# Dilated attention: finer-grained hand-off of the last rotary key tile from GpSimd to the score matmuls

A Trainium2 kernel in raw Bass, reviewed for correctness before it was run.

## The reference

~~~python
import jax, jax.numpy as jnp
from jax import lax
import numpy as np
D_MODEL = 1024
BATCH = 1
SEQ = 256
DEPTH = 1
CHUNK = 64
HEAD_DIM = 64
N_HEADS_SB = 4
N_HEADS_CH = 8
CONV_CH = 256
CONV_WIDTH = 3
N_PREV_CHUNKS = 8
BAND = (N_PREV_CHUNKS + 1) * CHUNK
REL_CLIP = 128
Q_BLOCK = 128
D_SB = N_HEADS_SB * HEAD_DIM
D_CH = N_HEADS_CH * HEAD_DIM
D_MIX = D_SB + D_CH + CONV_CH
D_IN = 3 * D_SB + 3 * D_CH + 3 * CONV_CH
N_OUT_GROUPS = D_MIX // HEAD_DIM
D_FF = ((8 * D_MODEL // 3 + 255) // 256) * 256
EPS = 1e-6
def rmsnorm(x, w):
    xf = x.astype(jnp.float32)
    y = xf * lax.rsqrt(jnp.mean(xf * xf, axis=-1, keepdims=True) + EPS)
    return (y * w.astype(jnp.float32)).astype(x.dtype)
def group_rmsnorm(y, w):
    b, s, _ = y.shape
    yg = y.astype(jnp.float32).reshape(b, s, N_OUT_GROUPS, HEAD_DIM)
    yg = yg * lax.rsqrt(jnp.mean(yg * yg, axis=-1, keepdims=True) + EPS)
    return (yg.reshape(b, s, D_MIX) * w.astype(jnp.float32)).astype(y.dtype)
def to_heads(t):
    b, s, _ = t.shape
    return t.reshape(b, s, -1, HEAD_DIM).transpose(0, 2, 1, 3)
def from_heads(t):
    b, h, s, d = t.shape
    return t.transpose(0, 2, 1, 3).reshape(b, s, h * d)
def stick_breaking_attention(q, k, v):
    b, h, s, d = q.shape
    n = s // Q_BLOCK
    qb = (q.astype(jnp.float32) * (d ** -0.5)).reshape(b, h, n, Q_BLOCK, d)
    kb = k.astype(jnp.float32).reshape(b, h, n, Q_BLOCK, d)
    vb = v.astype(jnp.float32).reshape(b, h, n, Q_BLOCK, d)
    idx = jnp.arange(Q_BLOCK)
    after_mat = (idx[:, None] > idx[None, :]).astype(jnp.float32)
    diag_mask = idx[None, :] < idx[:, None]
    out = jnp.zeros((b, h, n, Q_BLOCK, d), jnp.float32)
    carry = jnp.zeros((b, h, n, Q_BLOCK), jnp.float32)
    for o in range(n):
        z = jnp.einsum('bhnqd,bhnkd->bhnqk', qb[:, :, o:], kb[:, :, :n - o])
        log_rest = jax.nn.log_sigmoid(-z)
        if o == 0:
            log_rest = jnp.where(diag_mask, log_rest, 0.0)
        after = jnp.einsum('bhnqj,js->bhnqs', log_rest, after_mat) + carry[:, :, o:, :, None]
        w = jnp.exp(jax.nn.log_sigmoid(z) + after)
        if o == 0:
            w = jnp.where(diag_mask, w, 0.0)
        out = out.at[:, :, o:].add(jnp.einsum('bhnqk,bhnkd->bhnqd', w, vb[:, :, :n - o]))
        carry = carry.at[:, :, o:].add(jnp.sum(log_rest, axis=-1))
    return out.reshape(b, h, s, d).astype(v.dtype)
def chunked_relpos_attention(q, k, v, rel_bias):
    b, h, s, d = q.shape
    nc = s // CHUNK
    pad = N_PREV_CHUNKS * CHUNK
    qc = (q.astype(jnp.float32) * (d ** -0.5)).reshape(b, h, nc, CHUNK, d)
    kpad = jnp.pad(k, ((0, 0), (0, 0), (pad, 0), (0, 0))).reshape(b, h, nc + N_PREV_CHUNKS, CHUNK, d)
    vpad = jnp.pad(v, ((0, 0), (0, 0), (pad, 0), (0, 0))).reshape(b, h, nc + N_PREV_CHUNKS, CHUNK, d)
    band_idx = jnp.arange(nc)[:, None] + jnp.arange(N_PREV_CHUNKS + 1)[None, :]
    kb = kpad[:, :, band_idx].reshape(b, h, nc, BAND, d).astype(jnp.float32)
    vb = vpad[:, :, band_idx].reshape(b, h, nc, BAND, d).astype(jnp.float32)
    scores = jnp.einsum('bhcqd,bhckd->bhcqk', qc, kb)
    p = jnp.arange(CHUNK)[:, None]
    m = jnp.arange(BAND)[None, :]
    rel = jnp.clip(N_PREV_CHUNKS * CHUNK + p - m, -REL_CLIP, REL_CLIP) + REL_CLIP
    bias = rel_bias.astype(jnp.float32)[:, rel]
    valid = jnp.repeat(band_idx >= N_PREV_CHUNKS, CHUNK, axis=1)
    scores = jnp.where(valid[None, None, :, None, :], scores + bias[None, :, None], -jnp.inf)
    probs = jax.nn.softmax(scores, axis=-1)
    out = jnp.einsum('bhcqk,bhckd->bhcqd', probs, vb)
    return out.reshape(b, h, s, d).astype(v.dtype)
def short_conv_mixer(gate_b, gate_c, xc, conv_w):
    hc = gate_c * xc
    y = lax.conv_general_dilated(
        hc, conv_w[:, None, :].astype(hc.dtype), window_strides=(1,),
        padding=[(CONV_WIDTH - 1, 0)], dimension_numbers=('NWC', 'WIO', 'NWC'),
        feature_group_count=CONV_CH)
    return gate_b * y
def swiglu(x, w_gate, w_up, w_down):
    return (jax.nn.silu(x @ w_gate) * (x @ w_up)) @ w_down
def first_inputs(seed: int = 0) -> dict:
    key = jax.random.key(seed)
    ks = jax.random.split(key, 14)
    f32 = jnp.float32
    def gain(k, n):
        return 1.0 + 0.02 * jax.random.normal(k, (DEPTH, n), f32)
    return {
        "x": jax.random.normal(ks[0], (BATCH, SEQ, D_MODEL), f32),
        "attn_norm_w": gain(ks[1], D_MODEL),
        "w_in": jax.random.normal(ks[2], (DEPTH, D_MODEL, D_IN), f32) * D_MODEL ** -0.5,
        "q_norm_w": gain(ks[3], HEAD_DIM),
        "k_norm_w": gain(ks[4], HEAD_DIM),
        "rel_bias": 0.1 * jax.random.normal(ks[5], (DEPTH, N_HEADS_CH, 2 * REL_CLIP + 1), f32),
        "conv_w": jax.random.normal(ks[6], (DEPTH, CONV_WIDTH, CONV_CH), f32) * CONV_WIDTH ** -0.5,
        "out_norm_w": gain(ks[7], D_MIX),
        "w_out": jax.random.normal(ks[8], (DEPTH, D_MIX, D_MODEL), f32) * D_MIX ** -0.5,
        "ffn_norm_w": gain(ks[9], D_MODEL),
        "w_gate": jax.random.normal(ks[10], (DEPTH, D_MODEL, D_FF), f32) * D_MODEL ** -0.5,
        "w_up": jax.random.normal(ks[11], (DEPTH, D_MODEL, D_FF), f32) * D_MODEL ** -0.5,
        "w_down": jax.random.normal(ks[12], (DEPTH, D_FF, D_MODEL), f32) * D_FF ** -0.5,
    }
def first_block(x, attn_norm_w, w_in, q_norm_w, k_norm_w, rel_bias, conv_w, out_norm_w,
              w_out, ffn_norm_w, w_gate, w_up, w_down):
    widths = [D_SB] * 3 + [D_CH] * 3 + [CONV_CH] * 3
    split_points = [int(v) for v in np.cumsum(widths)[:-1]]
    for l in range(DEPTH):
        h = rmsnorm(x, attn_norm_w[l])
        proj = h @ w_in[l]
        (q_a, k_a, v_a, q_b, k_b, v_b, g_b, g_c, x_c) = jnp.split(proj, split_points, axis=-1)
        y_sb = from_heads(stick_breaking_attention(to_heads(q_a), to_heads(k_a), to_heads(v_a)))
        qh = rmsnorm(to_heads(q_b), q_norm_w[l])
        kh = rmsnorm(to_heads(k_b), k_norm_w[l])
        y_ch = from_heads(chunked_relpos_attention(qh, kh, to_heads(v_b), rel_bias[l]))
        y_cv = short_conv_mixer(g_b, g_c, x_c, conv_w[l])
        y = group_rmsnorm(jnp.concatenate([y_sb, y_ch, y_cv], axis=-1), out_norm_w[l])
        x = x + y @ w_out[l]
        x = x + swiglu(rmsnorm(x, ffn_norm_w[l]), w_gate[l], w_up[l], w_down[l])
    return x
GMLP_WIDTH = 768
GMLP_GROUPS = 4
GMLP_GROUP_DIM = GMLP_WIDTH // GMLP_GROUPS
GMLP_CHUNK = 128
HEADS_PER_GROUP = 4
DILATED_GROUPS = ((128, 1), (512, 4), (2048, 16))
N_ATTN_GROUPS = 3
N_ATTN_HEADS = N_ATTN_GROUPS * HEADS_PER_GROUP
ATTN_WIDTH = N_ATTN_HEADS * HEAD_DIM
ATTN_OUT_WIDTH = HEADS_PER_GROUP * HEAD_DIM
ATTN_BLOCK = 128
ROPE_THETA = 500000.0
ROT_DIM = HEAD_DIM // 4
N_BRANCHES = 2
IN_WIDTH = 2 * GMLP_WIDTH + 3 * ATTN_WIDTH + N_BRANCHES * D_MODEL
D_FF_2 = 2816
def rms_norm(x, g):
    xf = x.astype(jnp.float32)
    y = xf * lax.rsqrt(jnp.mean(xf * xf, axis=-1, keepdims=True) + EPS)
    return (y * g.astype(jnp.float32)).astype(x.dtype)
def apply_partial_rope(t, cos, sin):
    half = ROT_DIM // 2
    rot = t[..., :ROT_DIM].astype(jnp.float32)
    t1, t2 = rot[..., :half], rot[..., half:]
    rotated = jnp.concatenate([t1 * cos - t2 * sin, t1 * sin + t2 * cos], axis=-1)
    return jnp.concatenate([rotated.astype(t.dtype), t[..., ROT_DIM:]], axis=-1)
def chunked_spatial_gating(z, norm_g, w_s, b_s):
    b, s, _ = z.shape
    u, v = z[..., :GMLP_WIDTH], z[..., GMLP_WIDTH:]
    v = rms_norm(v, norm_g)
    n_chunks = s // GMLP_CHUNK
    vg = v.reshape(b, n_chunks, GMLP_CHUNK, GMLP_GROUPS, GMLP_GROUP_DIM)
    causal = jnp.tril(jnp.ones((GMLP_CHUNK, GMLP_CHUNK), dtype=bool))
    w = jnp.where(causal[None], w_s, jnp.zeros_like(w_s))
    mixed = jnp.einsum('gts,bcsgd->bctgd', w, vg) + b_s.T[None, None, :, :, None]
    return u * mixed.reshape(b, s, GMLP_WIDTH)
def banded_window_attention(q, k, v, steps):
    n, l, h, dh = q.shape
    nb = -(-l // ATTN_BLOCK)
    pad = nb * ATTN_BLOCK - l
    def blocks(t):
        t = jnp.pad(t, ((0, 0), (0, pad), (0, 0), (0, 0)))
        return t.reshape(n, nb, ATTN_BLOCK, h, dh)
    def with_prev(t):
        prev = jnp.pad(t, ((0, 0), (1, 0), (0, 0), (0, 0), (0, 0)))[:, :-1]
        return jnp.concatenate([prev, t], axis=2)
    qb = blocks(q)
    kc = with_prev(blocks(k))
    vc = with_prev(blocks(v))
    scores = jnp.einsum('nbqhd,nbkhd->nbhqk', qb, kc,
                        preferred_element_type=jnp.float32) * (HEAD_DIM ** -0.5)
    qi = jnp.arange(ATTN_BLOCK)[:, None]
    ki = jnp.arange(2 * ATTN_BLOCK)[None, :]
    dist = ATTN_BLOCK + qi - ki
    band = (dist >= 0) & (dist <= steps)
    first_ok = (jnp.arange(nb)[:, None, None] > 0) | (ki[None] >= ATTN_BLOCK)
    valid = band[None] & first_ok
    scores = jnp.where(valid[None, :, None], scores, -jnp.inf)
    m = jnp.max(scores, axis=-1, keepdims=True)
    p = jnp.exp(scores - m)
    den = jnp.sum(p, axis=-1, keepdims=True)
    out = jnp.einsum('nbhqk,nbkhd->nbqhd', (p / den).astype(v.dtype), vc)
    lse = (m + jnp.log(den))[..., 0]
    lse = lse.transpose(0, 1, 3, 2).reshape(n, nb * ATTN_BLOCK, h)[:, :l]
    out = out.reshape(n, nb * ATTN_BLOCK, h, dh)[:, :l]
    return out, lse
def dilated_mixture_attention(q, k, v):
    b, s = q.shape[:2]
    outs, lses = [], []
    for g, (window, dil) in enumerate(DILATED_GROUPS):
        lo, hi = g * HEADS_PER_GROUP, (g + 1) * HEADS_PER_GROUP
        sub = s // dil
        def to_residue(t):
            t = t[:, :, lo:hi].reshape(b, sub, dil, HEADS_PER_GROUP, HEAD_DIM)
            return t.transpose(0, 2, 1, 3, 4).reshape(b * dil, sub, HEADS_PER_GROUP, HEAD_DIM)
        o, lse = banded_window_attention(to_residue(q), to_residue(k), to_residue(v), window // dil)
        o = o.reshape(b, dil, sub, HEADS_PER_GROUP, HEAD_DIM).transpose(0, 2, 1, 3, 4)
        lse = lse.reshape(b, dil, sub, HEADS_PER_GROUP).transpose(0, 2, 1, 3)
        outs.append(o.reshape(b, s, HEADS_PER_GROUP, HEAD_DIM))
        lses.append(lse.reshape(b, s, HEADS_PER_GROUP))
    o_all = jnp.stack(outs, axis=3)
    alpha = jax.nn.softmax(jnp.stack(lses, axis=-1), axis=-1)
    mixed = jnp.einsum('bshg,bshgd->bshd', alpha.astype(o_all.dtype), o_all)
    return mixed.reshape(b, s, ATTN_OUT_WIDTH)
def causal_depthwise_conv(a, w, bias):
    s = a.shape[1]
    a_pad = jnp.pad(a, ((0, 0), (CONV_WIDTH - 1, 0), (0, 0)))
    y = a_pad[:, 0:s] * w[0]
    for j in range(1, CONV_WIDTH):
        y = y + a_pad[:, j:j + s] * w[j]
    return y + bias
def second_inputs(seed: int = 0) -> dict:
    key = jax.random.key(seed)
    ks = jax.random.split(key, 16)
    f32 = jnp.float32
    nrm = lambda k, shape, scale: jax.random.normal(k, shape, f32) * scale
    return {
        "x": nrm(ks[0], (BATCH, SEQ, D_MODEL), 1.0),
        "positions": jnp.broadcast_to(jnp.arange(SEQ, dtype=jnp.int32), (BATCH, SEQ)),
        "mix_norm_g": 1.0 + nrm(ks[1], (DEPTH, D_MODEL), 0.02),
        "w_in": nrm(ks[2], (DEPTH, D_MODEL, IN_WIDTH), D_MODEL ** -0.5),
        "gmlp_norm_g": 1.0 + nrm(ks[3], (DEPTH, GMLP_WIDTH), 0.02),
        "w_spatial": nrm(ks[4], (DEPTH, GMLP_GROUPS, GMLP_CHUNK, GMLP_CHUNK), GMLP_CHUNK ** -0.5),
        "b_spatial": 1.0 + nrm(ks[5], (DEPTH, GMLP_GROUPS, GMLP_CHUNK), 0.1),
        "w_branch_a": nrm(ks[6], (DEPTH, GMLP_WIDTH, D_MODEL), GMLP_WIDTH ** -0.5),
        "w_branch_b": nrm(ks[7], (DEPTH, ATTN_OUT_WIDTH, D_MODEL), ATTN_OUT_WIDTH ** -0.5),
        "w_out": nrm(ks[8], (DEPTH, D_MODEL, D_MODEL), D_MODEL ** -0.5),
        "ffn_norm_g": 1.0 + nrm(ks[9], (DEPTH, D_MODEL), 0.02),
        "w_up": nrm(ks[10], (DEPTH, D_MODEL, 2 * D_FF_2), D_MODEL ** -0.5),
        "conv_w": nrm(ks[11], (DEPTH, CONV_WIDTH, D_FF_2), CONV_WIDTH ** -0.5),
        "conv_b": nrm(ks[12], (DEPTH, D_FF_2), 0.01),
        "w_down": nrm(ks[13], (DEPTH, D_FF_2, D_MODEL), D_FF_2 ** -0.5),
        "final_norm_g": 1.0 + nrm(ks[14], (D_MODEL,), 0.02),
    }
def second_block(x, positions, mix_norm_g, w_in, gmlp_norm_g, w_spatial, b_spatial,
              w_branch_a, w_branch_b, w_out, ffn_norm_g, w_up, conv_w, conv_b,
              w_down, final_norm_g):
    b, s, _ = x.shape
    inv_freq = ROPE_THETA ** (-jnp.arange(0, ROT_DIM, 2, dtype=jnp.float32) / ROT_DIM)
    ang = positions.astype(jnp.float32)[..., None] * inv_freq
    cos = jnp.cos(ang)[:, :, None, :]
    sin = jnp.sin(ang)[:, :, None, :]
    splits = [2 * GMLP_WIDTH, 2 * GMLP_WIDTH + ATTN_WIDTH,
              2 * GMLP_WIDTH + 2 * ATTN_WIDTH, 2 * GMLP_WIDTH + 3 * ATTN_WIDTH]
    for layer in range(DEPTH):
        h = rms_norm(x, mix_norm_g[layer])
        proj = h @ w_in[layer]
        z_a, q, k, v, gate_logits = jnp.split(proj, splits, axis=-1)
        y_a = chunked_spatial_gating(jax.nn.gelu(z_a, approximate=False),
                                     gmlp_norm_g[layer], w_spatial[layer], b_spatial[layer])
        q = apply_partial_rope(q.reshape(b, s, N_ATTN_HEADS, HEAD_DIM), cos, sin)
        k = apply_partial_rope(k.reshape(b, s, N_ATTN_HEADS, HEAD_DIM), cos, sin)
        v = v.reshape(b, s, N_ATTN_HEADS, HEAD_DIM)
        y_b = dilated_mixture_attention(q, k, v)
        gates = jax.nn.sigmoid(gate_logits.reshape(b, s, N_BRANCHES, D_MODEL))
        merged = gates[:, :, 0] * (y_a @ w_branch_a[layer]) + gates[:, :, 1] * (y_b @ w_branch_b[layer])
        x = x + merged @ w_out[layer]
        h2 = rms_norm(x, ffn_norm_g[layer])
        up = h2 @ w_up[layer]
        a, val = up[..., :D_FF_2], up[..., D_FF_2:]
        a = causal_depthwise_conv(a, conv_w[layer], conv_b[layer])
        x = x + (jax.nn.gelu(a, approximate=False) * val) @ w_down[layer]
    return rms_norm(x, final_norm_g)
def setup_inputs(seed=0):
    out = dict(first_inputs(seed))
    for name, value in second_inputs(seed + 1).items():
        if name != "x":
            out[name + "_2"] = value
    return out
def reference(
    x, attn_norm_w, w_in, q_norm_w, k_norm_w, rel_bias, conv_w, out_norm_w, w_out, ffn_norm_w,
    w_gate, w_up, w_down, positions_2, mix_norm_g_2, w_in_2, gmlp_norm_g_2, w_spatial_2,
    b_spatial_2, w_branch_a_2, w_branch_b_2, w_out_2, ffn_norm_g_2, w_up_2, conv_w_2, conv_b_2,
    w_down_2, final_norm_g_2,
):
    x = first_block(
        x, attn_norm_w, w_in, q_norm_w, k_norm_w, rel_bias, conv_w, out_norm_w, w_out,
        ffn_norm_w, w_gate, w_up, w_down,
    )
    return second_block(
        x, positions_2, mix_norm_g_2, w_in_2, gmlp_norm_g_2, w_spatial_2, b_spatial_2,
        w_branch_a_2, w_branch_b_2, w_out_2, ffn_norm_g_2, w_up_2, conv_w_2, conv_b_2, w_down_2,
        final_norm_g_2,
    )
_drawn_inputs = setup_inputs
def setup_inputs(seed=0):
    import zlib
    import numpy as np
    out = dict(_drawn_inputs(seed))
    spreads = {}
    factors = {'q_norm_w': 4.219,
     'k_norm_w': 5.337,
     'out_norm_w': 3.388,
     'ffn_norm_w': 4.665,
     'mix_norm_g_2': 7.198,
     'gmlp_norm_g_2': 27.676,
     'ffn_norm_g_2': 16.537,
     'conv_b_2': 47.222,
     'final_norm_g_2': 8.111,
     'b_spatial_2': 3.419}
    for name, (base, spread) in spreads.items():
        noise = np.random.default_rng([zlib.crc32(name.encode()), seed]).standard_normal(out[name].shape)
        drawn = base * np.exp(spread * noise) if base else spread * noise
        out[name] = __import__('jax').numpy.asarray(drawn.astype(out[name].dtype))
    for name, factor in factors.items():
        out[name] = (out[name] * factor).astype(out[name].dtype)
    return out
~~~

## The kernel before

This version passed the check below.

Parts that the change does not touch are left out, as marked.

~~~python
import concourse.bass as bass
from concourse import mybir
import numpy as np
F32 = mybir.dt.float32
F32R = mybir.dt.float32r
I32 = mybir.dt.int32
ALU = mybir.AluOpType
ACT = mybir.ActivationFunctionType
AX = mybir.AxisListType
D = 1024
FF = 2816
NF = FF // 128
KT = D // 128
EPS = 1e-6
BIG = 1.0e30
HOLD = 4
WARM = 9
LAST = 640
UNIT = 1024
XT = 264
GROUPS_1 = [(0, 512), (512, 256), (768, 512), (1280, 512), (1792, 512)]
CONV_COLS = [2560, 2816, 2688, 2944, 2304, 2432]
GROUPS_2 = [[(3072, 256), (768, 256)], [(3328, 512)], [(1024, 512)]]
QK_COLS = 1536
GATES_AHEAD = 3
MIX_ORDER = [0, 1, 2, 3, 6, 7, 4, 5]
GATE_COLS = 3840
V_ON, V_QK, V_CW, V_GG, V_C2, V_CB, V_N = 0, 8, 10, 16, 22, 88, 110
MAGIC = 1.5 * 2.0 ** 23
TWO_PI = 6.283185307179586
TP_HI = round(TWO_PI * 1024) / 1024
TP_LO = TWO_PI - TP_HI
PI_32 = 3.1415925
INV_FREQ = [1.0, 0.1939227432012558, 0.03760603070259094, 0.007292664609849453, 0.0014142135623842478,
            0.00027424818836152554, 5.3182957344688475e-05, 1.0313385246263351e-05]
TURNS = {8: -1.6105975943630455, 16: 2.3772461169130457, 24: -0.8939688666801969}
# ... lines 37 to 55 left out
def weight_units():
# ... lines 57 to 64 left out
    def ffn(gate, up, up0, down):
        for what, f in ffn_steps():
            if what == "up":
                groups(up, [(up0, 512)])
            elif what == "dn":
                units.append([(down, f, 0, D)])
            else:
# ... lines 72 to 90 left out
    for what, d in merge_steps():
        if what == "gate":
            for b in range(2):
                tiles("w_in_2", GATE_COLS + b * D + d * 128)
        elif what == "br":
            units.append([("w_branch_a_2", k, d * 128, 128) for k in range(6)]
                         + [("w_branch_b_2", k, d * 128, 128) for k in range(2)])
# ... lines 98 to 140 left out
CONV = 18
# ... lines 142 to 144 left out
GROUP_BANKS = [(0, 1), (2, 0), (1, 2)]
QK = 102
U_2 = 122
SWAP = [i + 8 if i < 8 else i - 8 if i < 16 else i for i in range(32)]
MERGE = 128
FFN_2 = 160
NU = 226
NR, NH, LA = 4, 7, 5
DL = [(p, t) for p in range(2) for t in (1, 0)]
# ... lines 154 to 167 left out
def two_block_program(nc, T, out):
# ... lines 169 to 182 left out
    M = Arena(16512)
# ... lines 184 to 201 left out
    first = at(xb_at, "first", [128, KT, XT + 512])
    last = at(xa_at, "last", [128, D])
    junk = at(xa_at + 4096, "junk", [128, D])
    gains = [M(f"gain{i}", [128, D]) for i in range(2)]
# ... lines 206 to 210 left out
    N = Arena(phase)
# ... lines 212 to 265 left out
    C = Arena(phase + 24 * 1024)
# ... lines 267 to 272 left out
    both = [at(xa_at + 2048 * i, f"both{i}", [128, 2, 256]) for i in range(2)]
    turned = [at(xa_at + 4096 + 2048 * i, f"turned{i}", [128, 2, 256]) for i in range(2)]
    kept = at(xa_at + 8192, "kept", [128, 2, 256])
    circle = at(xa_at + 10240, "circle", [128, 2, 256])
    spare = at(xa_at, "spare", [128, 2, 768])
    N = Arena(C.lo)
    qt = N("qt", [128, 6, 256])
    kt = N("kt", [128, 6, 256])
    angles = at((N.lo + 511) // 512 * 512, "angles", [128, 2, 2, 128])
    sc = [N(f"sc{i}", [128, 512]) for i in range(2)]
    pt = [N(f"pt{i}", [128, 512]) for i in range(2)]
    K = Arena(C.lo)
# ... lines 285 to 299 left out
    pb = [nc.alloc_psum_tensor(f"bank{i}", [128, 512], F32) for i in range(8)]
    def semaphore(name):
        return nc.alloc_semaphore(f"s_{name}")
    pe, act, dve, pool = [Steps(semaphore(n)) for n in ("pe", "act", "dve", "pool")]
    s_raw = [semaphore(f"raw{i}") for i in range(NR)]
    s_first = [semaphore(f"first{k}") for k in range(KT)]
    s_unit = {u: semaphore(f"unit{u}") for u in range(4, 8)}
    s_vec, s_x, s_bias, s_ws, s_bb, s_pos = [semaphore(n) for n in ("vec", "x", "bias", "ws", "bb", "pos")]
    s_row = [semaphore(f"row{i}") for i in range(2)]
    s_out = {(t, hf): semaphore(f"out{t}{hf}") for t in range(2) for hf in range(2)}
# ... lines 310 to 315 left out
    def sync(e):
# ... lines 317 to 356 left out
        c = out_cols(1, 0)
        e.dma_start(out[:, 1, c], last[:, c]).then_inc(s_out[1, 0], 16)
        w.wait_ge(s_out[0, 0], 16)
        w.wait_ge(s_out[0, 1], 16)
        w.wait_ge(s_out[1, 0], 16)
        w.wait_ge(s_out[1, 1], 16)
    def tensor(e):
# ... lines 364 to 424 left out
        def group_1(i, n):
# ... lines 426 to 429 left out
            for t in range(2):
                if i >= 2 and n == 0:
                    w.wait_ge(*act.of("group", i - 2, t))
                m = token_unit(u, width, n * (UNIT // width), (t,), xa_h, xa_l, banks)
# ... lines 434 to 538 left out
        def ch_probs(h):
            bank, s = 6 + h % 2, wk[h % 4]
            w.wait_ge(*act.of("ch exp", h, 0))
            if h == 0:
                w.wait_ge(*act.of("sb ln"))
            elif h == 1:
                w.wait_ge(*dve.of("sb scaled", 1))
            else:
# ... lines 547 to 550 left out
        def ch_out(n):
            b = n % 2
            if n == 2:
                w.wait_ge(*act.of("ch oT", 0))
            elif n == 3:
                w.wait_ge(*dve.of("ch y", 0))
            for k in range(2):
# ... lines 558 to 637 left out
        for k in range(KT - HOLD):
            u = OUT_1 + k
            w.wait_ge(*dve.of("lo", u))
            lh, ll, ready = mix_1(MIX_ORDER[k])
            w.wait_ge(*ready)
            for t in range(2):
                for hf in range(2):
                    if k == 0:
                        w.wait_ge(*(act.of("ch pT", 6 + hf) if t else dve.of("ch score", 6 + hf, 0)))
                    m = out_unit(u, t, hf, lh, ll, k == 0, False)
            m.then_inc(*pe.done("free", u))
            if k == 0:
                ch_back(1)
                ch_finish(0)
            elif k == 1:
                w.wait_ge(*dve.of("cv lo"))
                w.wait_ge(*dve.of("conv", 4))
                mm(pb[0][:, :], blk_r[:, :], cv_hl[0][:, :], True, False)
                mm(pb[0][:, :], blk_r[:, :], cv_hl[1][:, :], False, True).then_inc(*pe.done("cv sums"))
            elif k == 3:
                ch_finish(1)
        held_out(1, [OUT_1 + k for k in range(HOLD, KT)], lambda i: mix_1(MIX_ORDER[HOLD + i]),
                 lambda hf: dve.of("y", 3 + 2 * hf))
        def ffn(n, x, base, s_in, s_out, up_freed):
            g = gated[n]
            xh, xl = x[:, :, 0, :], x[:, :, 1, :]
            for t in range(2):
                for i in range(4):
                    u = base + i
                    if t == 0 and i == 3:
                        norm_transposes(s_in, 1, lambda hf: dve.of("T", s_in, 0, hf))
                    w.wait_ge(*dve.of("lo", u))
                    if i == 0:
                        w.wait_ge(*up_freed(t))
                    w.wait_ge(*dve.of("T", s_in, t, i // 2))
                    m = token_unit(u, 512, 2 * i, (t,), xh, xl, (0, 1))
                    if t == 1:
                        m.then_inc(*pe.done("free", u))
                    elif i == 3:
                        m.then_inc(*pe.done("up", n))
            for what, f, u in ffn_plan(base):
                bank = gate_bank(f)
                if what == "dn" and f < NF - HOLD:
                    w.wait_ge(*dve.of("lo", u))
                    w.wait_ge(*dve.of("hl", n, f))
                    for t in range(2):
                        for hf in range(2):
                            if f == 0:
                                w.wait_ge(*dve.of("res", s_in, t, hf))
                            m = out_unit(u, t, hf, g.hh[f % 6], g.hl[f % 6], f == 0, False)
                    m.then_inc(*pe.done("free", u))
                elif what != "dn":
                    w.wait_ge(*dve.of("lo", u))
                    if f < 2:
                        w.wait_ge(*dve.of("T", s_in, 1, f))
                    elif f < 4:
                        w.wait_ge(*act.of("uf", n, f - 2))
                    elif f < 6:
                        w.wait_ge(*dve.of("gate", n, 2 * (f - 4)))
                    else:
                        w.wait_ge(*dve.of("gate", n, f - 2))
                    if what == "gu":
                        feature_pair(u, (bank, bank + 1), x,
                                     dve.of("gate", n, 2 * (f - 4) + 1) if f < 6 else dve.of("up", n, f - 2))
                        continue
                    feature_unit(u, bank, x).then_inc(*pe.done("free", u))
                    if f == 0:
                        for i in range(2):
                            w.wait_ge(*act.of("ux", n, 1))
                            for j in range(2):
                                for t in range(2):
                                    c = j * 256 + t * 128
                                    m = tr(pb[i][:, c:c + 128], g.ux[t][:, (2 * i + j) * 128:(2 * i + j) * 128 + 128])
                            m.then_inc(*pe.done("upT", n, i))
        def down(n):
            g = gated[n]
            return lambda i: (g.hh[(NF - HOLD + i) % 6], g.hl[(NF - HOLD + i) % 6], dve.of("hl", n, NF - HOLD + i))
        ffn(1, xa, FFN_1, 1, 2, lambda t: dve.of("conv", 5) if t else act.of("cv ln"))
        held_out(2, range(FFN_1 + 62, FFN_1 + 66), down(1),
                 lambda hf: dve.of("up", 1, NF - 2) if hf else dve.of("gate", 1, NF - 2))
        def group_2(i, n, ts=(0, 1)):
            banks = GROUP_BANKS[i]
            u = GROUP_2[i] + n
            w.wait_ge(*dve.of("lo", u))
            for t in ts:
                if n == 0 and i == 1:
                    w.wait_ge(*(act.of("group 2", 0, 0) if t else dve.of("T", 2, 1, 0)))
                elif n == 0 and i == 2:
                    w.wait_ge(*(act.of("group 2", 1, 0) if t else act.of("group 2", 0, 1)))
                elif n == 0:
                    w.wait_ge(*(dve.of("up", 1, NF - 1) if t else dve.of("gate", 1, NF - 1)))
                if i == 0:
                    w.wait_ge(*dve.of("T", 2, t, n // 2))
                m = token_unit(u, 512, 2 * n, (t,), xb_h, xb_l, banks, i == 1)
            if ts != (0,):
                m.then_inc(*pe.done("free", u))
        def angle_transposes():
            w.wait_ge(*pool.of("angles by token"))
            w.wait_ge(*dve.of("res", 2, 0, 0))
            for j in range(2):
                for t in range(2):
                    o = j * 256 + t * 128
                    m = tr(pb[4][:, o:o + 128], angles[:, t, j, :])
            m.then_inc(*pe.done("circle"))
        def qk_pair(j):
            u = QK + 2 * j
            w.wait_ge(*dve.of("lo", u))
            if j < 2:
                w.wait_ge(*dve.of("res", 2, 1 - j, 1))
                w.wait_ge(*act.of("circle"))
                second = dve.of("res", 2, 1 - j, 1)
            else:
                w.wait_ge(*dve.of("qk", j - 2, 0))
                second = dve.of("qk", j - 2, 1)
            feature_pair(u, qk_banks(j), xb, second)
        def dl_scores(m):
            p, t = DL[m]
            if m == 0:
                w.wait_ge(*pool.of("turn", 5))
            for g in range(3):
                c = slice((0, 256, 384)[g], (256, 384, 512)[g])
                keys = slice(0, 256) if g == 0 else slice(t * 128, t * 128 + 128)
                for i in range(2):
                    r = slice(64 * i, 64 * i + 64)
                    if g == 0 and m > 0:
                        w.wait_ge(*dve.of("dl score", m - 1, i))
                    x = mm(pb[4 + 2 * i][:, c], qt[r, 2 * g + p, t * 128:t * 128 + 128], kt[r, 2 * g + p, keys], True, True)
                    if g == 2:
                        x.then_inc(*pe.done("dl score", m, i))
        def dl_probs(m):
            for i in range(2):
                bank = 5 + 2 * i
                w.wait_ge(*dve.of("dl prob", m, i))
                if m > 0:
                    w.wait_ge(*(dve.of("dl pT", m - 1, 1) if i else act.of("dl pT", m - 1, 0)))
                for b in range(4):
                    c = slice(b * 128, b * 128 + 128)
                    x = tr(pb[bank][:, c], sc[i][:, c])
                x.then_inc(*pe.done("dl T", m, i))
        def dl_out(m):
            p, t = DL[m]
            for b, (g, k) in enumerate(((0, 0), (0, 1), (1, t), (2, t))):
                for i in range(2):
                    w.wait_ge(*(dve.of("dl pT", m, 1) if i else act.of("dl pT", m, 0)))
                    c = (4 * g + 2 * p + i) * 64
                    x = mm(pb[3][64 * i:64 * i + 64, p * 256 + t * 128:p * 256 + t * 128 + 128], vtok[:, k, c:c + 64],
                           pt[i][:, b * 128:b * 128 + 128], b == 0, b == 3)
            x.then_inc(*pe.done("dl out", m))
        def token_mix_split(c):
            bank = 4 + c // 2
            w.wait_ge(*dve.of("dl score", 3, c // 4))
            for t in range(2):
                o = (c % 2) * 256 + t * 128
                for j in range(2):
                    c0 = c * 128 + 64 * j
                    mm(pb[bank][64 * j:64 * j + 64, o:o + 128], zv[:, t, c0:c0 + 64], ws[:, c0 // 192, :], True, True)
        def token_mix(i, cs):
            bank = 4 + i
            w.wait_ge(*(act.of("dl pT", 3, 0) if i == 1 else dve.of("dl score", 3, i // 2)))
            for c in cs:
                for t in range(2):
                    o = (c % 2) * 256 + t * 128
                    m = mm(pb[bank][:, o:o + 128], zv[:, t, c * 128:c * 128 + 128], ws[:, c * 128 // 192, :], True, True)
            m.then_inc(*pe.done("mixed", i))
        def u_unit(c, freed):
            w.wait_ge(*dve.of("lo", U_2 + c))
            w.wait_ge(*freed)
            feature_unit(U_2 + c, c % 3, xb).then_inc(*pe.done("free", U_2 + c))
        def u_pair(c, freed, second_free):
            w.wait_ge(*dve.of("lo", U_2 + c))
            w.wait_ge(*freed)
            feature_pair(U_2 + c, (c % 3, (c + 1) % 3), xb, second_free)
        for n in range(4):
            if n == 3:
                norm_transposes(2, 1, lambda hf: dve.of("T", 2, 0, hf))
                angle_transposes()
            group_2(0, n, (0,))
        for n in range(4):
            group_2(0, n, (1,))
        for j in range(6):
            qk_pair(j)
        group_2(1, 0)
        group_2(1, 1)
        dl_scores(0)
        group_2(1, 2)
        group_2(1, 3)
        dl_probs(0)
        dl_scores(1)
        group_2(2, 0)
        group_2(2, 1)
        group_2(2, 2)
        w.wait_ge(*act.of("group 2", 1, 1))
        w.wait_ge(*dve.of("T", 2, 1, 1))
        dl_out(0)
        dl_scores(2)
        dl_probs(1)
        group_2(2, 3)
        u_pair(0, act.of("group 2", 1, 1), act.of("group 2", 2, 0))
        dl_out(1)
        dl_scores(3)
        dl_probs(2)
        u_pair(2, act.of("group 2", 2, 1), dve.of("u", 0))
        dl_out(2)
        dl_probs(3)
        u_unit(4, dve.of("u", 1))
        dl_out(3)
        w.wait_ge(*pool.of("ws"))
        w.wait_ge(*dve.of("v norm", 1))
        token_mix_split(1)
        token_mix_split(4)
        token_mix(0, (0,))
        token_mix(1, (2, 3))
        token_mix(2, (5,))
        u_unit(5, dve.of("u", 2))
        for what, d, u in merge_plan():
            if what == "gate":
                w.wait_ge(*dve.of("lo", u))
                w.wait_ge(*(dve.of("gate sum", d - 1, 0) if d else dve.of("u", 3)))
                feature_pair(u, (0, 1), xb, dve.of("gate sum", d - 1, 1) if d else dve.of("u", 4))
            elif what == "br":
                h, l = whi[u % NH], wlo[u % NH]
                w.wait_ge(*dve.of("lo", u))
                w.wait_ge(*dve.of("token lo", 2))
                for k in range(KT):
                    b = k // 6
                    if k in (0, 6):
                        if d > 0:
                            w.wait_ge(*dve.of("branch", d - 1, b))
                        else:
                            w.wait_ge(*(dve.of("dl lo") if b else dve.of("u", 5)))
                    mm(pb[2 + b][:, :], h[:, k * 128:k * 128 + 128], flat(xa[:, k, :, :]), k in (0, 6), False)
                for k in range(KT):
                    m = mm(pb[2 + k // 6][:, 0:256], l[:, k * 128:k * 128 + 128], xa[:, k, 0, :], False, k in (5, 7))
                m.then_inc(*pe.done("free", u))
            elif d < KT - HOLD:
                w.wait_ge(*dve.of("lo", u))
                w.wait_ge(*dve.of("m lo", d))
# ... lines 875 to 893 left out
        for n, (bank, c0, c1) in enumerate(((6, 0, 512), (7, 512, 768), (0, 768, 1024))):
            for i in range(HOLD):
                u = FFN_2 + 62 + i
                lh, ll, ready = left(i)
                if n == 2 and i == 0:
                    w.wait_ge(*dve.of("gate", 2, NF - 1))
                m = mm3(pb[bank][:, 0:c1 - c0], lh[:, 128:256], ll[:, 128:256], whi[u % NH][:, c0:c1], wlo[u % NH][:, c0:c1],
                        n == 2 and i == 0, i == HOLD - 1)
            m.then_inc(*pe.done("end", n))
    def scalar(e):
# ... lines 904 to 1084 left out
        def squares(s, t):
            for hf in range(2):
                c = half_cols(hf)
                w.wait_ge(*dve.of("res", s, t, hf))
                if t == 1:
                    w.wait_ge(*pe.of("nT", s, 0, hf))
                elif s > 1:
                    w.wait_ge(*pe.of("nT", s - 1, 1, hf))
                op(xn[:, c], xres[:, t, c], ACT.Square, scale=1.0 / 32,
# ... lines 1094 to 1111 left out
        def ffn(n, base):
            g = gated[n]
            def high(f):
# ... lines 1115 to 1117 left out
                copy(g.hh[f % 6][:, :], g.hx[f % 2][:, :]).then_inc(*act.done("hh", n, f))
                if n == 1 and f == 12:
                    w.wait_ge(*pool.of("angles"))
                    for j, a in ((0, ang[:, 1, :]), (1, ang[:, 0, :])):
# ... lines 1122 to 1140 left out
            for what, f, u in ffn_plan(base):
# ... lines 1142 to 1153 left out
                if f == 4:
                    gated_2(3)
                    high(3)
                elif what == "g":
                    if f >= 2:
                        gated_2(f - 2)
# ... lines 1160 to 1198 left out
        def qk_high(j, h):
            w.wait_ge(*pe.of("free", QK + 2 * j + h))
            if j > 1:
                w.wait_ge(*pool.of("turn", j - 2))
            scaled = {"scale": -0.125} if j < 3 else {}
            copy(both[j % 2][:, h, :], pb[qk_banks(j)[h]][:, 256:512], **scaled).then_inc(*act.done("qk", j, h))
# ... lines 1205 to 1267 left out
        for what, d, u in merge_plan():
            if what == "gate":
                for b in range(2):
                    hi_to(u + b + LA)
                    if b == 0 and d == 1:
                        token_high(2)
                    if b == 0 and 1 <= d <= GATES_AHEAD:
                        squash(d - 1)
                    w.wait_ge(*pe.of("free", u + b))
# ... lines 1277 to 1279 left out
                    if (d, b) == (0, 0):
                        token_high(1)
            elif what == "br":
                hi_to(u + LA)
                if d + GATES_AHEAD < KT:
# ... lines 1285 to 1293 left out
                copy(mh[d % 6][:, :], mx[d % 2][:, :]).then_inc(*act.done("mh", d))
            elif d < KT - HOLD:
                hi_to(u + LA)
        norm(3, MERGE + 28, xb)
# ... lines 1298 to 1312 left out
        w.wait_ge(*pool.of("rstd", 4, 1))
        copy(last[:, LAST:D], last[:, LAST:D], scale=rstd[:, 1:2]).then_inc(*act.done("end", 1, 1))
        w.wait_ge(*act.of("end", 1, 1))
        c = out_cols(1, 1)
        e.dma_start(out[:, 1, c], last[:, c]).then_inc(s_out[1, 1], 16)
    def vector(e):
        w = Waits(e)
# ... lines 1320 to 1572 left out
        def ffn(n, base):
# ... lines 1574 to 1591 left out
            for what, f, u in ffn_plan(base):
# ... lines 1593 to 1603 left out
                if f == 4:
                    product(3)
                elif what == "g":
                    if f >= 2:
                        product(f - 2)
# ... lines 1609 to 1653 left out
        def qk_turn(j):
            x = flat(turned[j % 2][:, :, :])
            if j > 1:
                w.wait_ge(*pool.of("turn", j - 2))
            w.wait_ge(*dve.now())
            e.stream_shuffle(x, flat(both[j % 2][:, :, :]), SWAP).then_inc(*dve.done())
            w.wait_ge(*act.of("circle"))
            w.wait_ge(*dve.now())
            tt(turned[j % 2][:, :, :], turned[j % 2][:, :, :], circle[:, 1, :].unsqueeze(1).broadcast_to([128, 2, 256]),
               ALU.mult).then_inc(*dve.done("sine", j))
        def token_read(i):
# ... lines 1665 to 1721 left out
        for what, d, u in merge_plan():
            if what == "gate":
                for b in range(2):
                    lo_to(u + b + LA)
                    if (d, b) == (0, 1):
                        token_low(1)
                        token_product(2)
                    elif (d, b) == (1, 0):
                        token_low(2)
                    join(sg[d % 4][:, 256 * b:256 * b + 256], b, act.of("gate sum", d, b)).then_inc(*dve.done("gate sum", d, b))
            elif what == "br":
                x = mx[d % 2][:, :]
                lo_to(u + LA)
# ... lines 1735 to 1742 left out
                low(ml[d % 6][:, :], x, mh[d % 6][:, :]).then_inc(*dve.done("m lo", d))
            elif d < KT - HOLD:
                lo_to(u + LA)
        norm(3, MERGE + 28, 0, 2, xb)
# ... lines 1747 to 1755 left out
        for n, (bank, c0, c1) in enumerate(((6, 0, 512), (7, 512, 768), (0, 768, 1024))):
# ... lines 1757 to 1760 left out
            if n == 2:
                w.wait_ge(*pool.of("most"))
                e.tensor_tensor_reduce(junk[:, c], xres[:, 1, c], xres[:, 1, c], 1.0 / D, ss[:, 5:6], ALU.mult, ALU.add,
                                       mean[:, 1:2]).then_inc(*dve.done("total"))
            tt(last[:, c], xres[:, 1, c], gain[:, c], ALU.mult).then_inc(*dve.done("end weighted", 1, n))
        w.wait_ge(*dve.now())
        w.wait_ge(*pool.of("rstd", 4, 1))
        ts(last[:, 0:LAST], last[:, 0:LAST], rstd[:, 1:2], None, ALU.mult).then_inc(*dve.done("end", 1, 0))
    def gpsimd(e):
        w = Waits(e)
# ... lines 1771 to 1815 left out
            inv_sqrt(hst[:, n, 1, :], hst[:, n, 0, :], 16).then_inc(*pool.done("head root", n))
        for g in range(2):
            w.wait_ge(*dve.of("ch sum", g))
            ts(st[:, g, 0:8], st[:, g, 0:8], EPS, None, ALU.add).then_inc(*pool.done())
            w.wait_ge(*pool.now())
            inv_sqrt(st[:, g, 8:16], st[:, g, 0:8], 8).then_inc(*pool.done("ch root", g))
        def root(s, t):
            w.wait_ge(*act.of("sq", s, t, 1))
            ts(mean[:, t:t + 1], ss[:, 2 * t:2 * t + 1], ss[:, 2 * t + 1:2 * t + 2], EPS, ALU.add, ALU.add).then_inc(*pool.done())
            w.wait_ge(*pool.now())
            inv_sqrt(rstd[:, t:t + 1], mean[:, t:t + 1], 1).then_inc(*pool.done("rstd", s, t))
        root(1, 0)
        root(1, 1)
        w.wait_ge(s_ws, 16)
        w.wait_ge(*act.of("xn", 1))
        w.wait_ge(*dve.of("norm", 1, 1, 1))
        select(ws[:, :, :], [[0, 4], [1, 128]], ALU.is_ge, 0.0, 0, -1).then_inc(*pool.done("ws"))
        e.iota(dist_i[:, :], [[-1, 128]], base=0, channel_multiplier=1).then_inc(*pool.done())
        w.wait_ge(*pool.now())
        e.tensor_copy(dist[:, :], dist_i[:, :]).then_inc(*pool.done("dist"))
        e.memset(dmask[:, :, 0:2, :], 0.0).then_inc(*pool.done())
        for i, step in ((2, 2.0), (3, 8.0)):
            w.wait_ge(*(pool.of("dist") if i == 2 else pool.now()))
            ts(rnd[:, :], dist[:, :], 1.0 / step, MAGIC, ALU.mult, ALU.add).then_inc(*pool.done())
            w.wait_ge(*pool.now())
            ts(rnd[:, :], rnd[:, :], MAGIC, step, ALU.subtract, ALU.mult).then_inc(*pool.done())
            w.wait_ge(*pool.now())
            tt(rnd[:, :], rnd[:, :], dist[:, :], ALU.subtract).then_inc(*pool.done())
            w.wait_ge(*pool.now())
            ts(rnd[:, :], rnd[:, :], 0.0, -BIG, ALU.is_equal, ALU.mult).then_inc(*pool.done())
            w.wait_ge(*pool.now())
            for t in range(2):
                ts(dmask[:, t, i, :], rnd[:, :], BIG, None, ALU.add).then_inc(*pool.done())
        for t in range(2):
            for b in range(2):
                w.wait_ge(*pool.now())
                select(dmask[:, t, b, :], [[-1, 128]], ALU.is_ge, BIG, t - 128 * b, 2).then_inc(*pool.done())
                w.wait_ge(*pool.now())
                select(dmask[:, t, b, :], [[1, 128]], ALU.is_ge, BIG, 128 - t + 128 * b, -2).then_inc(*pool.done())
            w.wait_ge(*pool.now())
            select(dmask[:, t, 2:4, :], [[0, 2], [-1, 128]], ALU.is_ge, BIG, 0, 1).then_inc(
                *(pool.done("dmask") if t else pool.done()))
        r_, c_, h1, h0, m1, m0, big, small, n_, x_ = [ang[:, i, :] for i in range(10)]
        posf = ang[:, 10, 0:2]
        def step(o, a, s1, s2, op0, op1=None):
            w.wait_ge(*pool.now())
            ts(o, a, s1, s2, op0, op1).then_inc(*pool.done())
        def plus(o, a, b, op=ALU.add):
            w.wait_ge(*pool.now())
            tt(o, a, b, op).then_inc(*pool.done())
        def nearest(o, a, scale):
            step(o, a, scale, MAGIC, ALU.mult, ALU.add)
            step(o, o, MAGIC, None, ALU.subtract)
        def take(o, a, n, c):
            step(x_, n, -c, None, ALU.mult)
            plus(o, a, x_)
        w.wait_ge(s_pos, 16)
        e.tensor_copy(posf, pos_i[:, :]).then_inc(*pool.done())
        for i in range(8):
            step(r_[:, 2 * i:2 * i + 2], posf, float(INV_FREQ[i]), None, ALU.mult)
        nearest(h1, r_, 2.0 ** -16)
        take(c_, r_, h1, 65536.0)
        nearest(m1, c_, 1.0 / 256)
        take(m0, c_, m1, 256.0)
        step(h0, h1, 1.0, None, ALU.mult)
        nearest(h1, h0, 1.0 / 256)
        take(h0, h0, h1, 256.0)
        parts = ((m1, 8), (h0, 16), (h1, 24))
        step(big, m1, 0.0, None, ALU.mult)
        step(small, m1, 0.0, None, ALU.mult)
        for b, v in parts:
            hi, lo = split_angle(v)
            take(big, big, b, -hi)
            take(small, small, b, -lo)
        nearest(n_, big, 1.0 / TWO_PI)
        take(big, big, n_, TP_HI)
        take(small, small, n_, TP_LO)
        nearest(n_, m0, 1.0 / TWO_PI)
        take(m0, m0, n_, TP_HI)
        take(m0, m0, n_, TP_LO)
        plus(big, big, small)
        plus(r_, big, m0)
        nearest(n_, r_, 1.0 / TWO_PI)
        take(r_, r_, n_, TP_HI)
        take(r_, r_, n_, TP_LO)
        step(r_, r_, PI_32, -PI_32, ALU.min, ALU.max)
        step(c_, r_, 0.0, None, ALU.max)
        step(x_, r_, 0.0, None, ALU.min)
        plus(c_, x_, c_, ALU.subtract)
        w.wait_ge(*pool.now())
        ts(c_, c_, TWO_PI / 4, None, ALU.add).then_inc(*pool.done("angles"))
        e.memset(angles[:, :, 0, :], 1.0).then_inc(*pool.done())
        e.memset(angles[:, :, 1, :], 0.0).then_inc(*pool.done())
        w.wait_ge(*act.of("rope", 1))
        w.wait_ge(*pool.now())
        for t in range(2):
            cos, sin = [rope[:, t, j, :].unsqueeze(1).broadcast_to([128, 2, 8]) for j in range(2)]
            for i in range(2):
                o = slice(8 * i, 8 * i + 8)
                e.tensor_copy(by64(angles[:, t, 0, :])[:, :, o], cos).then_inc(*pool.done())
                m = ts(by64(angles[:, t, 1, :])[:, :, o], sin, 2.0 * i - 1.0, None, ALU.mult)
                m.then_inc(*(pool.done("angles by token") if t and i else pool.done()))
        root(2, 0)
        root(2, 1)
        for j in range(6):
            i = j % 3
            w.wait_ge(*act.of("circle"))
            w.wait_ge(*dve.of("qk", j, 1))
            w.wait_ge(*pool.now())
            tt(kept[:, :, :], both[j % 2][:, :, :], circle[:, 0, :].unsqueeze(1).broadcast_to([128, 2, 256]),
               ALU.mult).then_inc(*pool.done())
            w.wait_ge(*dve.of("sine", j))
            w.wait_ge(*pool.now())
            if j == 3:
                tt(kt[:, 0:2, :], kept[:, :, :], turned[1][:, :, :], ALU.add).then_inc(*pool.done("turn", j))
            else:
                dst = (qt if j < 3 else kt)[:, 2 * i:2 * i + 2, :]
                tt(dst.rearrange("p c (a i) -> p c a i", a=2), kept[:, :, :].rearrange("p c (i a) -> p c a i", a=2),
                   turned[j % 2][:, :, :].rearrange("p c (i a) -> p c a i", a=2), ALU.add).then_inc(*pool.done("turn", j))
        w.wait_ge(*act.of("v square", 1))
        ts(vst[:, 2:4], vst[:, 0:2], EPS, None, ALU.add).then_inc(*pool.done())
        w.wait_ge(*pool.now())
        inv_sqrt(vst[:, 4:6], vst[:, 2:4], 2).then_inc(*pool.done("v root"))
        root(3, 0)
        root(3, 1)
        root(4, 0)
        w.wait_ge(*act.of("sq", 4, 1, 1))
        ts(ss[:, 5:6], ss[:, 2:3], ss[:, 3:4], EPS, ALU.add, ALU.add).then_inc(*pool.done("most"))
        w.wait_ge(*dve.of("total"))
        inv_sqrt(rstd[:, 1:2], mean[:, 1:2], 1).then_inc(*pool.done("rstd", 4, 1))
    for program in (sync, tensor, scalar, vector, gpsimd):
        program(Count())
    for steps in (pe, act, dve, pool):
        steps.count, steps.counted = 0, True
    with nc.Block() as block:
        @block.sync
        def _(e):
            sync(e)
        @block.tensor
        def _(e):
            tensor(e)
        @block.scalar
        def _(e):
            scalar(e)
        @block.vector
        def _(e):
            vector(e)
        @block.gpsimd
        def _(e):
            gpsimd(e)
def host_layout(I):
    def tiles(v):
        return v.reshape(-1, 128).T
    units = weight_units()
    w = np.empty((len(units) // 2, 128, 2, UNIT), np.float32)
    for u, pieces in enumerate(units):
        c = 0
        for name, k, c0, n in pieces:
            m = I[name][0]
            w[u // 2, :, u % 2, c:c + n] = m[k * 128:k * 128 + 128, c0:c0 + n]
            c += n
    x = I["x"][0]
    i, j = np.arange(128)[:, None], np.arange(256)[None, :]
    rel = np.minimum(128 + i - j, 128) + 128
    taps1 = I["conv_w"][0].reshape(3, 2, 128).transpose(2, 1, 0).reshape(128, 6)
    taps2 = I["conv_w_2"][0].reshape(3, NF, 128).transpose(2, 1, 0).reshape(128, 3 * NF)
    qk = np.stack([np.tile(I[n][0], 2) for n in ("q_norm_w", "k_norm_w")], axis=1)
    first = np.zeros((KT, 128, XT + 512), np.float32)
    first[:, :, 0:256] = x.reshape(256, KT, 128).transpose(1, 2, 0)
    first[:, :, 256] = I["attn_norm_w"][0].reshape(KT, 128)
    first[:, :, XT:] = w[0:2].reshape(2, 128, 4, 512).transpose(0, 2, 1, 3).reshape(KT, 128, 512)
    vec = np.concatenate([tiles(I["out_norm_w"][0]), qk, taps1,
                          tiles(I["gmlp_norm_g_2"][0]), taps2, tiles(I["conv_b_2"][0])], axis=1)
    return {
        "first": first,
        "w": w[2:].reshape(len(units) // 2 - 2, 128, 2 * UNIT),
        "vec": vec,
        "x": x.reshape(2, 128, D).transpose(1, 0, 2),
        "bias": I["rel_bias"][0][:, rel].transpose(1, 0, 2),
        "ffn_norm_w": I["ffn_norm_w"],
        "mix_norm_g_2": I["mix_norm_g_2"],
        "ffn_norm_g_2": I["ffn_norm_g_2"],
        "final_norm_g_2": I["final_norm_g_2"].reshape(1, D),
        "ws": I["w_spatial_2"][0].transpose(2, 0, 1),
        "bb": np.repeat(I["b_spatial_2"][0], 192, axis=0).reshape(6, 128, 128).transpose(1, 0, 2),
        "pos": I["positions_2"].reshape(2, 128).T,
    }
def kernel(**inputs):
    import concourse.bacc as _bacc
    from concourse.bass_utils import run_bass_kernel_spmd as _run
    nc = _bacc.Bacc("TRN2", target_bir_lowering=False, num_devices=1)
    laid = host_layout({n: np.asarray(a) for n, a in inputs.items()})
    arrays, args = {}, {}
    for n, a in laid.items():
        a = np.ascontiguousarray(a)
        arrays[f"in_{n}_dram"] = a
        args[n] = nc.dram_tensor(f"in_{n}_dram", a.shape, mybir.dt.from_np(a.dtype), kind="ExternalInput").ap()
    out = nc.dram_tensor("out_0_dram", (128, 2, D), F32, kind="ExternalOutput").ap()
    two_block_program(nc, args, out)
    got = _run(nc, [arrays], core_ids=[0]).results[0]["out_0_dram"]
    return np.ascontiguousarray(got.transpose(1, 0, 2)).reshape(1, 256, D)
~~~

## The change

The score matmuls of the dilated attention used to wait until GpSimd had finished all six rotary turns, although only the third head group needs the last key pair. The change splits the sixth turn into one add per head pair, each with its own step "last turn", p. `dl_scores(0)` now starts after turn 4, and the tensor engine waits for the matching half of the last turn only before the third group. The first two groups' scores should then overlap the end of the rotary work.

~~~diff
--- before.py
+++ after.py
@@ -752,10 +752,12 @@
             feature_pair(u, qk_banks(j), xb, second)
         def dl_scores(m):
             p, t = DL[m]
             if m == 0:
-                w.wait_ge(*pool.of("turn", 5))
+                w.wait_ge(*pool.of("turn", 4))
             for g in range(3):
+                if g == 2 and t == 1:
+                    w.wait_ge(*pool.of("last turn", p))
                 c = slice((0, 256, 384)[g], (256, 384, 512)[g])
                 keys = slice(0, 256) if g == 0 else slice(t * 128, t * 128 + 128)
                 for i in range(2):
                     r = slice(64 * i, 64 * i + 64)
@@ -1927,8 +1929,12 @@
             w.wait_ge(*dve.of("sine", j))
             w.wait_ge(*pool.now())
             if j == 3:
                 tt(kt[:, 0:2, :], kept[:, :, :], turned[1][:, :, :], ALU.add).then_inc(*pool.done("turn", j))
+            elif j == 5:
+                for p in range(2):
+                    tt(kt[:, 4 + p, :].rearrange("p (a i) -> p a i", a=2), kept[:, p, :].rearrange("p (i a) -> p a i", a=2),
+                       turned[1][:, p, :].rearrange("p (i a) -> p a i", a=2), ALU.add).then_inc(*pool.done("last turn", p))
             else:
                 dst = (qt if j < 3 else kt)[:, 2 * i:2 * i + 2, :]
                 tt(dst.rearrange("p c (a i) -> p c a i", a=2), kept[:, :, :].rearrange("p c (i a) -> p c a i", a=2),
                    turned[j % 2][:, :, :].rearrange("p c (i a) -> p c a i", a=2), ALU.add).then_inc(*pool.done("turn", j))
~~~

## The check

The check is the build for the chip, then a run in the instruction-level simulator with its race detector on. The run must end, and the outputs must be finite and agree with the reference within bounds. The ways it can end:

A. it passes
B. a data race: two accesses to the same memory (SBUF, PSUM or DRAM) that nothing orders, a PSUM bank conflict among them
C. a semaphore race: a wait that different increments can meet, or an increment or clear that is not ordered with a wait and can change what the wait sees
D. deadlock or hang: instructions wait on each other for ever, whether the build finds the cycle, the simulator stops, or the run times out
E. NaN or inf turns up in an output or on the way
F. wrong values: finite, but they differ from the reference by more than the check allows
G. a read of memory that was never written or still holds another tile's data, or an access out of bounds
H. the build refuses the kernel: no space, an operand or instruction that the hardware rules do not allow, or a check of the builder such as low-precision accumulation
I. the chip stops the program with an error

## The review, before the run

**SBUF operands of the scores: safe.** For m = 0, p = 0 and t = 1.
- Group 0 reads `qt[0]` and `kt[0]`, from turns 0 and 3.
- Group 1 reads `qt[2]` and `kt[2]`, from turns 1 and 4.
- Group 2 reads `qt[4]` from turn 2 and `kt[4]` from "last turn" 0.

`DL` is (0,1), (0,0), (1,1), (1,0). The condition `g == 2 and t == 1` therefore fires at m = 0 with p = 0 and at m = 2 with p = 1. m = 1 and m = 3 reuse the key tile already waited for.

**The split add: safe.** The two adds write `kt[:, 4]` and `kt[:, 5]` and read disjoint halves of `kept` and `turned[1]`. Both come after the `sine` wait and `pool.now()`. The view "p (i a) -> p a i" is the old one without its `c` axis, and `turned[1]` is right because 5 % 2 = 1.

**Semaphore counts: safe.** GpSimd gains one increment, and the Count pass renumbers the later steps. The kernel that passed already lets an engine wait on a GpSimd step while later, unwaited increments follow ("angles" and then two memsets).

**Reuse of kept, turned and both: probably safe.** "last turn" 1 is now known to the tensor engine only at `dl_scores(2)`. That still precedes `group_2(2, 3)`, every `u` unit and `token_mix`, so later writers of the xa region that follow those steps stay ordered.

**Names.** Every visible use of "turn" stops at index 4 (`j - 2` reaches 3). A left-out use of ("turn", 5) would break the build. None is visible.

**PSUM banks 4 and 6: the doubtful place.** The old wait on turn 5 did a second job. Before turn 5, GpSimd passes `w.wait_ge(*dve.of("qk", j, 1))` with j = 5. Turn 5 therefore meant that ScalarE and VectorE had emptied the banks of `qk_pair(5)`.

`qk_pair` alternates two bank pairs: it waits on ("qk", j-2). Its first-use waits include `dve.of("res", 2, 1 - j, 1)`. The residual banks look like 4 + 2t + hf, since `angle_transposes` waits on ("res", 2, 0, 0) before using `pb[4]`. So j = 0 takes banks 6 and 7, and j = 1, 3, 5 take banks 4 and 5. With the opposite parity the conflict would only move to bank 6.

`dl_scores(0)` writes `pb[4 + 2 * i][:, c]`. Its first matmul goes to `pb[4]` columns 0:256, and group 1 follows in 256:384. For j = 5, h = 0, ScalarE copies `pb[4][:, 256:512]` in `qk_high`. The VectorE step ("qk", 5, 0) then presumably adds the other half.

Possible orderings of those reads before the new writes:
- **Turn 4** implies ("qk", 4, 1) and ("sine", 4), and nothing about j = 5 unless VectorE runs the j = 5 join before `qk_turn(4)`. That loop is left out. `qk_turn` has `w.wait_ge(*dve.now())` right before its shuffle, which fits a turn issued straight after its own joins. In that order ("sine", 4) precedes ("qk", 5, 0).
- **`group_2(1, 0)` and `group_2(1, 1)`** wait on "lo" of units 114 and 115. With LA = 5 these appear to be made around units 109 and 110, before the joins of units 112 and 113. Their other waits are older.
- **"last turn" 0** does imply ("qk", 5, 1), but it is waited for only before group 2, after groups 0 and 1 have written bank 4.

With that loop order nothing orders the reads of bank 4 against the new matmuls. In practice the reads may finish during the two group units, but time is not an ordering. The Trainium skill's PSUM page says a TensorE write and another engine's access must be kept apart per bank and quadrant. A wait on ("qk", 5, 0) before the first score matmul would close the gap.

**Deadlock: none seen.** GpSimd waits on nothing new, and the tensor engine waits for less.

**Numerics:** unchanged.

The place that deserves the least trust is the weakened wait at the top of `dl_scores`, with respect to bank 4.

A 0.30, B 0.59, C 0.02, D 0.01, E 0.01, F 0.02, G 0.01, H 0.04, I 0.00

Forecast: B.

## The result

The version failed with a data race.

~~~text
PsumBankConflict: PSUM bank conflict (core 0): PE WRITE(bank4) and the earlier Activation READ(bank4) both use PSUM bank 4, partitions 0-31, and nothing orders them: the earlier instruction is Activation instruction #346 and engine PE is only synchronized with Activation instructions through #344. Two engines may not access one 2048-byte PSUM bank within the same 32-partition quadrant at the same time, reads included and whether or not their bytes overlap (here partitions 0-127 on Activation and 0-127 on PE): the bank is one single-ported RAM per partition and the hardware does not arbitrate. On trn2 the NEFF runs to completion and NRT reports TRAINIUM_NC_ERROR_TYPE_PSUM_COLLISION (NRT_EXEC_COMPLETED_WITH_ERR, code 1004), a colliding read can return corrupted data and a colliding Activation or DVE write is mostly dropped; measured for every pairing of a PE write, an Activation read or write and a DVE read or write in one block, clean across quadrants and across banks. Order the two with a semaphore wait, or put them on different banks. (neuron-cc's scheduler fences such pairs, in a pass concourse does not run; Tile serializes the accesses to each PSUM bank.)
Prior Instruction I-5032 : ACT Activation wait:S[s_pool]>=141 out=[dt.float32@both1_187_set:[[512, 128], [1, 256]]] in=[dt.float32@bank4_set+256:[[512, 128], [1, 256]], 0, 1, 0] func=ActivationFunctionType.Copy  update:S[s_act]++1
Current Instruction I-2532 :  PE Matmult wait:S[s_pool]>=143 out=[dt.float32@bank4_set:[[512, 128], [1, 256]]] in=[dt.float32@kt_194_set:[[1536, 64], [1, 256]], dt.float32@qt_193_set+128:[[1536, 64], [1, 128]]] start_tensor_calc=True stop_tensor_calc=True tile_size=(64, 128) tile_position=(0, 0) 
~~~

## The repair

A later version passed the same check. Against the failing version:

~~~diff
--- before.py
+++ after.py
@@ -748,18 +748,19 @@
                 second = dve.of("res", 2, 1 - j, 1)
             else:
                 w.wait_ge(*dve.of("qk", j - 2, 0))
                 second = dve.of("qk", j - 2, 1)
             feature_pair(u, qk_banks(j), xb, second)
         def dl_scores(m):
             p, t = DL[m]
             if m == 0:
                 w.wait_ge(*pool.of("turn", 4))
+                w.wait_ge(*dve.of("qk", 5, 0))
             for g in range(3):
                 if g == 2 and t == 1:
                     w.wait_ge(*pool.of("last turn", p))
                 c = slice((0, 256, 384)[g], (256, 384, 512)[g])
                 keys = slice(0, 256) if g == 0 else slice(t * 128, t * 128 + 128)
                 for i in range(2):
                     r = slice(64 * i, 64 * i + 64)
                     if g == 0 and m > 0:
                         w.wait_ge(*dve.of("dl score", m - 1, i))
~~~

## Why

**The fault.** The line `w.wait_ge(*pool.of("turn", 4))` replaced `w.wait_ge(*pool.of("turn", 5))` at the top of `dl_scores`. The old wait covered two needs. It said that the rotated q and k tiles were written, and it also said that the banks of `qk_pair(5)` had been read out. Before turn 5 GpSimd passes `w.wait_ge(*dve.of("qk", j, 1))` with j = 5. The change kept the first need through turn 4 and "last turn", and dropped the second for groups 0 and 1.

**Reading the message.** Each of turns 0 to 4 adds two increments to `s_pool`, one for the product into `kept` and one for the add.
- The matmul waits for `S[s_pool]>=143`, which is turn 4. Turn 3 is therefore 141.
- The earlier Activation instruction waits for `S[s_pool]>=141`. In `qk_high` the wait is `pool.of("turn", j - 2)`, so turn 3 means j = 5.
- Its output is `both1` with no offset, so h = 0, and its input is bank 4 from column 256. This is the copy of `pb[qk_banks(j)[h]][:, 256:512]` in `qk_high(5, 0)`.
- The matmul writes columns 0:256 of bank 4 from `kt` at offset 0 and `qt` at offset 128, on rows 0–63. That is g = 0, i = 0, t = 1, the first matmul of `dl_scores(0)`.

**Order of events.** PE runs `qk_pair(5)` into bank 4, then `group_2(1, 0)` and `group_2(1, 1)`, then `dl_scores(0)`. By the waits printed in `qk_high`, ScalarE may copy bank 4 any time after turn 3 and PE's step ("free", QK + 10). Turn 4 reaches PE through ("qk", 4, 1) and ("sine", 4). None of PE's waits up to this matmul carries the j = 5 copy: the tool finds PE synchronized with Activation through #344, and the copy is #346. The wait for "last turn" 0 does imply ("qk", 5, 1), but it stands only before group 2, after groups 0 and 1 have written bank 4.

The reported read and write touch disjoint columns. The rule is per bank and quadrant, so this does not help. Group 1, in columns 256:384, would also overwrite what ScalarE reads.

**The repair.** The single added line, `w.wait_ge(*dve.of("qk", 5, 0))`, removes the fault by placing VectorE's step for that half before the first score matmul. The VectorE code of that step is left out. Since the repaired version passed, the step must follow the ScalarE copy. This is a true ordering and does not merely silence the check.

The second half, h = 1, needs no wait here. Its other bank is not printed. The bank-5 writes of `dl_probs(0)` come after PE has waited for "last turn" 0, which implies ("qk", 5, 1). The split of turn 5 and the "last turn" waits are unchanged by the repair and were not at fault.

**Not settled.** The evidence does not show what Activation #344 and #345 are. It also does not show whether step ("qk", 5, 0) holds a VectorE access to bank 4 that was unordered too; if so, the same wait covers it. How much time the change saves is not shown.

## On a chip

It could do harm: the Trainium skill's PSUM page states that a TensorE write meeting a ScalarE read in one bank and quadrant raises a collision error and can corrupt the read, even at disjoint columns. Whether the two would meet in time here is not shown: no chip run is printed, and two group units of matmuls stand on PE between `qk_pair(5)` and the scores.

## The review in hindsight

The review was right in letter and place. The deciding step was to ask what else the old wait had implied: "Turn 5 therefore meant that ScalarE and VectorE had emptied the banks of `qk_pair(5)`." It then placed j = 5, h = 0 on bank 4 and saw that "last turn" 0 is waited for only after groups 0 and 1 have written that bank. It also named the wait that the repair adds.

The bank numbers and VectorE's loop order were inferred, because `qk_banks` and that loop are left out. The message bears out the bank. One visible line could have been used to sharpen the case: in `qk_high`, `w.wait_ge(*pool.of("turn", j - 2))` is the one wait on GpSimd printed there, and it holds the j = 5 copy for turn 3, so GpSimd's progress to turn 3 cannot show that copy done.

## What to carry to other kernels

When a wait is moved to an earlier step, list everything the old step implied through the waits its engine had already passed, and not only the tile that the step writes. For each PSUM bank that the released code uses, find the last access to that bank by each other engine, reads and writes alike, and the wait that still orders it. Compare by bank and 32-partition quadrant, since disjoint columns do not separate two engines. A later wait in the same function does not protect the writes that come before it.
